# A change to a kernel

A Trainium2 kernel in raw Bass. Each change is traced through the code before it is run; then its result is given, and at the end why.

## The inputs

From the reference program:

~~~python
D_MODEL = 2048
BATCH = 1
SEQ = 256
DEPTH = 2
HEAD_DIM = 128
N_HEADS = D_MODEL // HEAD_DIM
BLOCK = 128
GRID_W = 64
ROW_WIN = 8
COL_WIN = 16
A_HEADS = N_HEADS // 2
B_HEADS = N_HEADS // 2
DIFF_QK_DIM = HEAD_DIM // 2
LAMBDA_INIT = 0.2
C_HEADS = N_HEADS // 2
C_PATTERNS = ((128, 1), (512, 4), (2048, 16))
C_GROUPS = len(C_PATTERNS)
D_HEADS = N_HEADS // 2
D_KV_HEADS = D_HEADS // 4
D_HALF_WINDOW = 128
ROPE_THETA = 500000.0
ROPE_FRACTION = 4
RMS_EPS = 1e-6
NEG_INF = -1e30
EVEN_IN_WIDTHS = (
    A_HEADS * HEAD_DIM, A_HEADS * HEAD_DIM, A_HEADS * HEAD_DIM, A_HEADS * HEAD_DIM,
    B_HEADS * 2 * DIFF_QK_DIM, B_HEADS * 2 * DIFF_QK_DIM, B_HEADS * HEAD_DIM, B_HEADS * HEAD_DIM,
)
EVEN_OUT = A_HEADS * HEAD_DIM + B_HEADS * HEAD_DIM
ODD_OUT = C_HEADS * HEAD_DIM + D_HEADS * HEAD_DIM
kernel_name = "hybrid_natten_diff_dilated_swa_encoder"
_drawn_inputs = setup_inputs
def setup_inputs(seed: int = 0) -> dict:
    key = jax.random.key(seed)
    ks = jax.random.split(key, 16)
    d = D_MODEL
    def nrm(k, shape, scale):
        return jax.random.normal(k, shape, jnp.float32) * scale
    even_in = sum(EVEN_IN_WIDTHS)
    odd_in = sum(ODD_IN_WIDTHS)
    return {
        "x": nrm(ks[0], (BATCH, SEQ, D_MODEL), 1.0),
        "l0_pre_g": 1.0 + nrm(ks[1], (d,), 0.05),
        "l0_w_in": nrm(ks[2], (d, even_in), d ** -0.5),
        "l0_rpb": nrm(ks[3], (A_HEADS, 2 * ROW_WIN - 1, 2 * COL_WIN - 1), 0.5),
        "l0_lam_q1": nrm(ks[4], (DIFF_QK_DIM,), 0.1),
        "l0_lam_k1": nrm(ks[5], (DIFF_QK_DIM,), 0.1),
        "l0_lam_q2": nrm(ks[6], (DIFF_QK_DIM,), 0.1),
        "l0_lam_k2": nrm(ks[7], (DIFF_QK_DIM,), 0.1),
        "l0_subln_g": 1.0 + nrm(ks[8], (HEAD_DIM,), 0.05),
        "l0_w_out": nrm(ks[9], (EVEN_OUT, d), EVEN_OUT ** -0.5),
        "l0_post_g": 1.0 + nrm(ks[10], (d,), 0.05),
        "l1_pre_g": 1.0 + nrm(ks[11], (d,), 0.05),
        "l1_w_in": nrm(ks[12], (d, odd_in), d ** -0.5),
        "l1_sink": nrm(ks[13], (D_HEADS,), 1.0),
        "l1_w_out": nrm(ks[14], (ODD_OUT, d), ODD_OUT ** -0.5),
        "l1_post_g": 1.0 + nrm(ks[15], (d,), 0.05),
    }
def setup_inputs(seed=0):
    import zlib
    import numpy as np
    out = dict(_drawn_inputs(seed))
    spreads = {}
    factors = {'l1_sink': 8.0}
    for name, (base, spread) in spreads.items():
        noise = np.random.default_rng([zlib.crc32(name.encode()), seed]).standard_normal(out[name].shape)
        drawn = base * np.exp(spread * noise) if base else spread * noise
        out[name] = jnp.asarray(drawn.astype(out[name].dtype))
    for name, factor in factors.items():
        out[name] = (out[name] * factor).astype(out[name].dtype)
    return out
~~~

## The kernel

This version passes the check below. Parts that the changes do not touch are left out, as marked.

~~~python
from contextlib import ExitStack
import numpy as np
import concourse.bass as bass
from concourse import mybir
ALU = mybir.AluOpType
ACT = mybir.ActivationFunctionType
AX_X = mybir.AxisListType.X
F32 = mybir.dt.float32
F32R = mybir.dt.float32r
P = 128
SEQ = 256
D_MODEL = 2048
NT = SEQ // P
KT = D_MODEL // P
NB = 512
CK = 4
CHUNKS = KT // CK
HEAD = 128
UH = NB // HEAD
BODY = 3 * CHUNKS
RAW = 4
SPLIT = 3
ROOT = (6, 5)
# ... lines 24 to 31 stand in the diff
GRID_W = 64
ROWS = SEQ // GRID_W
RPB_R, RPB_C = 15, 31
SCALE = HEAD ** -0.5
SCALE_B = (HEAD // 2) ** -0.5
LAMBDA_INIT = 0.2
CREDIT = 1
CREDITED = ("o_full", "o_taken", "probs_turned", "pt_ready", "probs_ready", "unit_done", "o_squared", "roped")
BODIES = (5, 8)
LAYER_CHUNKS = [n * BODY + CHUNKS + OUT_BLOCKS * CHUNKS for n in BODIES]
CHUNK0 = (0, LAYER_CHUNKS[0])
ALL_CHUNKS = sum(LAYER_CHUNKS)
OUT_ORDER = ([(0, c) for c in range(3)] + [(1, c) for c in range(3)] + [(0, 3), (1, 3)]
             + [(2, c) for c in range(4)] + [(3, c) for c in range(4)])
OUT_SET = (1, 2, 0, 1)
START = ((0, 0), (1, 0), (0, 1), (1, 1), (2, 0), (2, 1), (3, 0), (3, 1))
GATE_SLOTS = (0, 1, 3, 5)
TURN_SLOTS = (2, 4, 5, 7)
OUT_SLOTS = tuple(CHUNKS + OUT_ORDER.index((n, 3)) + 1 for n in range(OUT_BLOCKS - 1))
# ... lines 51 to 53 left out
UNITS = (4, 11)
PROJ0 = (0, 3 * BODIES[0] + 1)
PARTS = ((0, 0), (0, 1), (1, 0))
# ... lines 57 to 62 left out
CONST_N = _at
class Unit:
    def __init__(self, kind, layer, body, index, step=0, mask=None):
        self.kind, self.layer, self.mask = kind, layer, mask
        self.step = step
        self.body = body + step
        self.index = index + step
# ... lines 70 to 77 left out
    def at(self, j):
# ... lines 79 to 88 left out
def build(nc, weights, x_turned, x_perm, consts, identity, pre_g, post_g, rpb, lam, subln, sink, out):
    with ExitStack() as ctx:
        def sb(name, shape, dt=F32):
            return ctx.enter_context(nc.sbuf_tensor(name, shape, dt))
        def sem(name):
            return ctx.enter_context(nc.semaphore(name))
        credit = sb("credit", [P, len(CREDITED)])
        raw = sb("raw", [P, RAW, CK * NB])
        w_hi = sb("w_hi", [P, SPLIT, CK * NB], F32R)
        w_lo = sb("w_lo", [P, SPLIT, CK * NB], F32R)
        act_hi = sb("act_hi", [P, KT, SEQ], F32R)
# ... lines 100 to 106 stand in the diff
            pass
        with nc.sbuf_tensor("q_hi", [P, 2, NT * UH, P], F32R) as q_hi:
            pass
        sb("q_room", [P, NT * UH, P], F32R)
        k_hi = sb("k_hi", [P, QUADS, NT * UH * QUAD], F32R)
        with nc.sbuf_tensor("qk_raw", [P, QUADS, 2, NT * UH * QUAD], F32) as qk_raw:
            pass
        qk_low = sb("qk_low", [P, QUADS, 2, NT * UH * QUAD], F32R)
        k_lo = qk_low[:, :, 1, :]
# ... lines 116 to 118 left out
        with nc.sbuf_tensor("lamv", [P, 4, 64], F32) as lamv, nc.sbuf_tensor("lamp", [P, 2, 64], F32) as lamp:
# ... lines 120 to 122 left out
        with nc.sbuf_tensor("shared_k", [P, 2, 2 * SEQ], F32R) as shared_k:
# ... lines 124 to 126 left out
        cst = sb("cst", [P, CONST_N])
        with nc.sbuf_tensor("q_lo", [P, 2, NT * UH, P], F32R) as q_lo:
            pass
        postg = sb("postg", [P, D_MODEL])
# ... lines 131 to 136 left out
        subg = sb("subg", [P, HEAD])
        sinkb = sb("sinkb", [P, 8])
        negsink = sb("negsink", [P, 8])
        pre_ss = sb("pre_ss", [P, NT, 4])
        ones = sb("ones", [P, 1])
        y_ss = sb("y_ss", [P, NT, OUT_BLOCKS])
# ... lines 143 to 148 stand in the diff
        rmax = sb("rmax", [P, 16])
        negm = sb("negm", [P, 16])
        usum = sb("usum", [P, 16])
        sinke = sb("sinke", [P, 16])
        bmax = sb("bmax", [P, 2, NT])
# ... lines 154 to 166 left out
        squares = [unit[:, blk, :, :].rearrange("p t n -> p (t n)") for blk in range(3)] + [
            unit_out[:, :, :].rearrange("p t n -> p (t n)")]
        by_row = scores[:, :, :].rearrange("p a n -> p (a n)")[:, 0:3 * SEQ].rearrange("p (b n) -> p b n", n=SEQ)
        bias_in = mix[:, :, :].rearrange("p t n -> p (t n)")
        bias_a = resid[:, :, :].rearrange("p t n -> p (t n)")
# ... lines 172 to 192 stand in the diff
        x_in = {h: sem(f"x_in{h}") for h in range(2, 2 * CHUNKS)}
        x_new = [sem(f"x_new{t}") for t in range(NT)]
        landed = [sem(f"landed{i}") for i in range(RAW)]
        bias_in_two = [sem(f"bias_in_two{i}") for i in range(UH)]
        def const(name):
            a, n = CONST_COLS[name]
            return cst[:, a:a + n]
# ... lines 200 to 209 left out
        def keys_of(src, j):
            return src.rearrange("p a (t h c) -> p t h a c", t=NT, h=UH)[:, :, j, :, :]
        def by_quads(dst):
            return dst.rearrange("p n (a c) -> p a n c", a=QUADS)
        def raw_quads(blk, rows=slice(0, P)):
            return qk_raw[rows, :, blk, :].rearrange("p a (n c) -> p a n c", c=QUAD)
        def turned_next(layer, u):
            first, end = (0, UNITS[0]) if layer == 0 else (UNITS[0], UNITS[1])
            at = first if u is None else u.index + 1
# ... lines 219 to 224 stand in the diff
        @block.sync
        def _(sp):
            def load_x(h):
                sp.dma_start(xT[:, 2 * h:2 * h + 2, :], x_turned[:, 2 * h:2 * h + 2, :]).then_inc(x_in[h], 16)
            for kt in range(CK):
                sp.dma_start(xT[:, kt, :], x_turned[:, kt, :]).then_inc(x_first[kt], 16)
                sp.dma_start(raw[:, 0, kt * NB:(kt + 1) * NB], weights[0][:, kt * NB:(kt + 1) * NB]).then_inc(
                    (w_first + landed)[kt], 16)
            for c in range(1, RAW):
                sp.dma_start(raw[:, c, :], weights[c]).then_inc(landed[c], 16)
                load_x(2 * c)
                load_x(2 * c + 1)
            def load(at, i=0):
                if at >= ALL_CHUNKS:
                    return
                sp.wait_ge(S["lo_ready"], at + BODY * i - RAW + 1)
                if isinstance(i, int):
                    src = weights[at + BODY * i]
# ... lines 243 to 254 stand in the diff
                sp.dma_start(p_moved[j, :, :, :, 0:n].rearrange("j a k n -> (a k) j n"),
                             p_blocks[:, 0:QUADS * n].rearrange("p (j n) -> p j n", j=QUADS)).then_inc(S["p_out"], 16)
                sp.wait_ge(S["p_out"], 16 * u.plain(j) + 16)
                for quad in range(QUADS):
                    sp.dma_start(probs[quad * QUAD:(quad + 1) * QUAD, j % 2, 0:QUADS * n].rearrange("k (a n) -> k a n", a=QUADS),
                                 p_moved[j, quad, :, :, 0:n].rearrange("a k n -> k a n")).then_inc(S["p_in"], 16)
            for layer in range(2):
                if layer == 0:
                    for at in (RAW, RAW + 1):
                        load(at)
                for u, b, i in loops(sp, layer):
                    for s in range(BODY):
                        if u is not None and u.by_blocks:
# ... lines 268 to 275 stand in the diff
            for t in range(NT):
                for n in range(OUT_BLOCKS):
                    cols = slice(n * NB, (n + 1) * NB)
                    sp.wait_ge(x_new[t], OUT_BLOCKS + n + 1)
                    sp.dma_start(out[t * P:(t + 1) * P, cols], resid[:, t, cols]).then_inc(S["out_sent"], 16)
            sp.wait_ge(S["out_sent"], 16 * NT * OUT_BLOCKS)
        @block.gpsimd
        def _(pool):
            for n, name in enumerate(CREDITED):
                pool.memset(credit[:, n:n + 1], 0.0).then_inc(S[name], CREDIT)
            pool.wait_ge(x_in[2 * CHUNKS - 1], 16)
            pool.dma_start(cst[:, :], consts).then_inc(S["consts_in"], 16)
# ... lines 288 to 291 left out
            for h in range(8):
                for t in range(NT):
                    for half in range(2):
# ... lines 295 to 297 left out
                        at = (h * NT + t) * SEQ
                        pool.dma_start(bias_in[half * 64:half * 64 + 64, at:at + SEQ].rearrange(
                            "p (j k) -> p j k", j=ROWS), src).then_inc(bias_in_two[h // 2], 16)
            def rotate(u, k, blk, cols, group):
# ... lines 302 to 310 left out
                idx = (slice(None),) * 3
                first, second, whole = idx + (slice(0, h),), idx + (slice(h, width),), idx + (slice(0, width),)
                count = 2 * (u.index - 2) + k
                pool.tensor_tensor(rc, v[whole], cos.to_broadcast(shape), ALU.mult).then_inc(S["rope_a"], 1)
                pool.tensor_tensor(rs[first], v[second], sin[first].to_broadcast(shape[:3] + [h]),
                                   ALU.mult).then_inc(S["rope_a"], 1)
                pool.tensor_tensor(rs[second], v[first], sin[second].to_broadcast(shape[:3] + [h]),
# ... lines 318 to 339 stand in the diff
                        pool.dma_start(resid[:, t, :], x_perm[t * P:(t + 1) * P, :]).then_inc(S["resid_in"], 16)
            pool.wait_ge(S["masked"], UH * 10)
            pool.dma_start(postg[:, :], post_g[1].partition_broadcast(P)).then_inc(S["postg_in"], 16)
        @block.tensor
        def _(pe):
            def products(g, buf, places, tiles, first, done=None, lower=None):
                if places[0] == (0, 0):
                    pe.wait_ge(S["lo_ready"], g + 1)
                terms = [(kk, t, act_hi, w) for kk, t in places for w in (w_hi, w_lo)]
                terms += [(kk, t, act_lo, w_hi) for kk, t in places]
                for n, (kk, t, a, w) in enumerate(terms):
                    if lower is not None and n == 2 * len(places):
                        pe.wait_ge(S["turn_taken"], lower)
# ... lines 353 to 364 left out
            def first_products(half):
                pair = (2 * half, 2 * half + 1)
                for kt in pair:
                    pe.wait_ge(S["x_hi"], kt + 1)
                    for w, part in ((w_hi, "hi"), (w_lo, "lo")):
                        if kt < CK - 1:
                            pe.wait_ge(S["first_" + part], kt + 1)
                        else:
                            pe.wait_ge(S[part + "_ready"], 1)
# ... lines 374 to 376 left out
                pe.wait_ge(S["turn_taken"], half + 1)
# ... lines 378 to 381 left out
                if half == 1:
                    m.then_inc(S["chunk_used"], 1)
# ... lines 384 to 396 left out
            def turn(f, srcs):
# ... lines 398 to 401 left out
                m.then_inc(S["turn_full"], 1)
# ... lines 403 to 406 left out
            def turn_mix(layer, c, f):
                if f == 0:
                    pe.wait_ge(S["gate_done"], 4 * layer + c + 1)
# ... lines 410 to 412 left out
            def turn_shared_k(u):
                pe.wait_ge(S["roped"], CREDIT + 2 * (u.index - 2) + 3)
                pe.wait_ge(S["o_taken"], u.head(0))
                for n, (h, t) in enumerate(((0, 0), (0, 1), (1, 0), (1, 1))):
                    m = nc.tensor.transpose(X[:, n * P:(n + 1) * P], unit[:, 2, t, h * HEAD:(h + 1) * HEAD], ident[:, :])
                m.then_inc(S["k_full"], 1)
            def score(u, j):
                if u.kind == "G":
                    pe.wait_ge(S["g_ready"], u.index - 5)
                elif u.kind == "D":
                    pe.wait_ge(S["qk_ready"], 2 * split_units(u) + j // UH + 1)
                    pe.wait_ge(S["k_ready"], 1)
                else:
                    pe.wait_ge(S["qk_ready"], 2 * split_units(u) + 2)
                if j > 0:
                    pe.wait_ge(S["masked"], u.plain(j))
                for t in range(NT):
                    mine = t * UH + j % UH
                    if u.kind == "G":
                        cols = slice(t * P, (t + 1) * P)
# ... lines 433 to 435 left out
                    cols = slice(t * SEQ, (t + 1) * SEQ)
                    for n, (a, b) in enumerate(PARTS):
                        mine_part = (q_hi, q_lo)[a][:, j // UH, mine, :]
                        if u.kind == "D":
                            m = nc.tensor.matmul(Y[:, cols], mine_part,
                                                 shared_k[:, b, j // UH * SEQ:(j // UH + 1) * SEQ],
                                                 start=(n == 0), stop=(n == len(PARTS) - 1))
                        else:
                            m = nc.tensor.matmul(Y[:, cols].rearrange("p (t a c) -> p t a c", t=NT, a=QUADS),
                                                 mine_part, keys_of((k_hi[:, :, :], k_lo)[b], j),
# ... lines 446 to 463 stand in the diff
                pe.wait_ge(S["probs_ready"], u.head(j) + 1)
                if j > 0:
                    pe.wait_ge(S["o_taken"], u.head(j))
                for t in range(NT):
                    for k in range(NT):
                        w, at = SEQ, (t * NT + k) * P
                        m = nc.tensor.transpose(X[:, at:at + P], p[:, t * w + k * P:t * w + (k + 1) * P], ident[:, :])
                m.then_inc(S["probs_turned"], 1)
            def weigh(u, j):
                pe.wait_ge(S["pt_ready"], u.head(j) + 1)
                if j == 0:
                    pe.wait_ge(S["proj_ready"], PROJ0[u.layer] + 3 * u.body)
                col = 2 * HEAD + (j // UH) * HEAD if u.kind == "D" else j * HEAD
                for t in range(NT):
                    if u.kind == "G":
                        m = nc.tensor.matmul(X[:, t * P:(t + 1) * P], pT[:, t * P:(t + 1) * P],
                                             unit[:, 2, t, col:col + HEAD], start=True, stop=True)
                    else:
                        for k in range(NT):
                            m = nc.tensor.matmul(X[:, t * P:(t + 1) * P], pT[:, (t * NT + k) * P:(t * NT + k + 1) * P],
                                                 unit[:, 2, k, col:col + HEAD], start=(k == 0), stop=(k == NT - 1))
                m.then_inc(S["o_full"], 1)
# ... lines 486 to 492 stand in the diff
                for j in u.stages(h, 0):
                    if u.kind == "B":
                        score_map(u, j, 0)
                    else:
                        score(u, j)
                if u.kind == "B":
# ... lines 499 to 504 left out
            for layer in range(2):
                if layer == 1:
                    turn_x(1)
                for u, b, i in loops(pe, layer):
                    for h in range(2 * BODY):
                        s, half = divmod(h, 2)
                        blk, c = divmod(s, CHUNKS)
                        if u is None and h < 8:
                            if layer == 1 and 1 <= h <= 6:
                                turn_x(h + 1)
                            if layer == 1 or h >= 2:
                                pe.wait_ge(S["turn_hi"], turns(16 * layer + h))
# ... lines 517 to 519 left out
                        if c == 0 and half == 0:
                            if u is not None:
                                pe.wait_ge(S["proj_ready"], PROJ0[layer] + 3 * (b + i) + blk - 2)
                            elif layer == 1:
                                pe.wait_ge(S["y_scaled"], (3, 4, 2)[blk])
# ... lines 525 to 534 left out
                B = BODIES[layer]
                g0 = CHUNK0[layer] + BODY * B
                for s in range(CHUNKS + len(OUT_ORDER) - 2):
                    n, c = (-1, s) if s < CHUNKS else OUT_ORDER[s - CHUNKS]
                    tiles = acc[0 if n < 0 else OUT_SET[n]]
                    for half in range(2):
# ... lines 541 to 551 left out
                        if half == 0 and s >= CHUNKS:
                            pe.wait_ge(S["turn_taken"], 16 * layer + 8 + 2 * (c + 1))
# ... lines 554 to 560 left out
                                   first_done=S["tile_done"] if c == CHUNKS - 1 else None)
        @block.scalar
        def _(act):
            def split_hi(at, i=0):
                if at >= ALL_CHUNKS:
                    return
                act.wait_ge(landed[at % RAW], 16 * (at // RAW + 1) + (16 * BODY // RAW) * i)
                if at >= SPLIT:
                    act.wait_ge(S["chunk_used"], at + BODY * i - SPLIT + 1)
                nc.scalar.activation(w_hi[:, at % SPLIT, :], raw[:, at % RAW, :], ACT.Copy).then_inc(S["hi_ready"], 1)
            def take(chunks, blk, dst):
                act.wait_ge(S["chunk_used"], chunks)
                for t in range(NT):
                    m = nc.scalar.activation(dst[:, t, :], acc[blk][t][:, :], ACT.Copy, scale=pre_r[:, t:t + 1])
                m.then_inc(S["proj_ready"], 1)
            def exps(u, j):
                act.wait_ge(S["negm_ready"], u.plain(j) + 1)
                if j >= 2:
                    act.wait_ge(S["probs_turned"], u.head(j) - 1)
                if j == 0:
                    act.wait_ge(S["unit_done"], CREDIT + u.index)
                    act.wait_ge(S["probs_turned"], u.head(0))
# ... lines 583 to 587 left out
                m.then_inc(S["probs_ready"], 1)
# ... lines 589 to 591 left out
            def exps_map(u, j, c):
                act.wait_ge(S[f"map{c}_neg"], u.diff(j) + 1)
                act.wait_ge(S["probs_ready"], u.head(j))
                for t in range(NT):
                    m = nc.scalar.activation(scores[:, c, t * SEQ:(t + 1) * SEQ], bank[1 - c][:, t * SEQ:(t + 1) * SEQ],
                                             ACT.Exp, bias=bneg[:, c, t:t + 1], scale=SCALE_B,
# ... lines 598 to 610 stand in the diff
                else:
                    nc.scalar.activation(by_quads(q_hi[:, 0, :, :]), raw_quads(0), ACT.Copy).then_inc(S["qk_hi"], 1)
# ... lines 613 to 618 stand in the diff
                act.wait_ge(S["o_full"], u.head(j))
                n = NT if u.kind == "G" else NT * NT
                nc.scalar.activation(pT[:, 0:n * P].rearrange("p (n a c) -> p a n c", a=QUADS, c=QUAD),
                                     probs[:, j % 2, 0:n * P].rearrange("p (a n c) -> p a n c", a=QUADS, c=QUAD),
                                     ACT.Copy).then_inc(S["pt_ready"], 1)
            def attention(u, h):
                if u is None:
                    return
# ... lines 627 to 635 stand in the diff
                if u.kind == "B":
                    for j in u.stages(h, 4):
                        act.wait_ge(S["o_full"], u.head(j) + 1)
                        act.wait_ge(S["o_squared"], CREDIT + u.diff(j))
                        if j == 0:
                            act.wait_ge(S["unit_done"], CREDIT + u.index)
# ... lines 642 to 644 left out
                        m.then_inc(S["o_squared"], 1)
# ... lines 646 to 651 left out
                if u.kind == "G" and h == 2 * BODY - 1:
                    act.wait_ge(S["m_diff"], u.index - 5)
                    nc.scalar.activation(wexp[:, :, :], dexp[:, :, :], ACT.Exp).then_inc(S["m_exp"], 1)
            def turned(f, layer):
                if f < 8:
# ... lines 657 to 659 left out
                    m.then_inc(S["turn_hi"], 1)
                    return
                act.wait_ge(S["turn_full"], f + 1 - 8)
                if 16 <= f < 24:
# ... lines 664 to 668 left out
                    m.then_inc(S["turn_hi"], 1)
# ... lines 670 to 678 left out
                m.then_inc(S["turn_hi"], 1)
# ... lines 680 to 687 left out
            def squares_of_new(t):
                if t == 0:
                    act.wait_ge(S["gate_done"], CHUNKS)
# ... lines 691 to 700 left out
            act.wait_ge(S["o_full"], CREDIT)
            nc.scalar.activation(warm[:, :], credit[:, 0:1], ACT.Copy)
            act.wait_ge(S["preg_in"], 16)
            for kt in range(CK):
                act.wait_ge(x_first[kt], 16)
                nc.scalar.activation(act_hi[:, kt, :], xT[:, kt, :], ACT.Copy, scale=preg[:, 0, kt:kt + 1]).then_inc(
                    S["x_hi"], 1)
                act.wait_ge((w_first + landed)[kt], 16)
                nc.scalar.activation(w_hi[:, 0, kt * NB:(kt + 1) * NB], raw[:, 0, kt * NB:(kt + 1) * NB], ACT.Copy).then_inc(
                    S["first_hi" if kt < CK - 1 else "hi_ready"], 1)
            for layer in range(2):
# ... lines 712 to 715 left out
                for u, b, i in loops(act, layer):
                    for s in range(BODY):
                        takes = ({ROOT[layer] + 1: 0, max(ROOT[layer] + 2, 2 * CHUNKS): 1} if u is None else
                                 {0: 2, CHUNKS: 0, 2 * CHUNKS: 1})
                        if s in takes:
                            blk = takes[s]
                            if u is None and blk == 0:
                                act.wait_ge(S["pre_rdy"], layer + 1)
# ... lines 724 to 730 stand in the diff
                        attention(u, 2 * s)
                        if u is None and 1 <= 2 * s + 1 <= 6:
                            turned(16 * layer + 2 * s + 2, layer)
                        split_hi(CHUNK0[layer] + BODY * b + s + 2, i)
                        attention(u, 2 * s + 1)
                        if layer == 0 and u is None and s == 10:
# ... lines 737 to 755 left out
                for s in range(CHUNKS + len(OUT_ORDER)):
                    if s == 0:
                        act.wait_ge(S["o_full"], CREDIT + HEADS[layer])
                        take(g0, 2, unit[:, 2, :, :])
                        if layer == 0:
                            act.wait_ge(S["rs_v"], 1)
                            nc.scalar.activation(bstd[:, :], row_sum[:, 16:32], ACT.Sqrt).then_inc(S["rs_s"], 1)
# ... lines 763 to 769 left out
                        out_squares(OUT_BLOCKS - 1, 0, S["tile_done"], layer + 1)
# ... lines 771 to 775 left out
                    if s in GATE_SLOTS:
# ... lines 777 to 779 left out
                        else:
                            act.wait_ge(S["gate_u"], CHUNKS * layer + c)
                        src = unit_out_flat if c == 3 else unit[:, c, :, :].rearrange("p t n -> p (t n)")
                        if c >= 2:
                            act.wait_ge(S["proj_ready"], PROJ0[layer] + 3 * BODIES[layer] + c - 2)
                        nc.scalar.activation(scores_flat, src, ACT.Tanh, scale=0.5).then_inc(S["tanh_done"], 1)
# ... lines 786 to 792 left out
        def _(dve):
            def split_lo(at, i=0):
                if at >= ALL_CHUNKS:
                    return
                dve.wait_ge(S["hi_ready"], at + BODY * i + 1)
                nc.vector.tensor_tensor(w_lo[:, at % SPLIT, :], raw[:, at % RAW, :],
                                        w_hi[:, at % SPLIT, :].bitcast(F32), ALU.subtract).then_inc(S["lo_ready"], 1)
            def turned(f, layer):
                dve.wait_ge(S["turn_hi"], turns(f))
                if f < 8:
# ... lines 803 to 805 left out
                    m.then_inc(S["turn_taken"], 1)
                    return
                if 16 <= f < 24:
# ... lines 809 to 815 left out
                    m.then_inc(S["turn_taken"], 1)
                    return
                for n in range(2):
                    kt = 2 * (f % 8) + n
                    src, hi, lo = bank[f % 2][:, n * SEQ:(n + 1) * SEQ], act_hi[:, kt, :].bitcast(F32), act_lo[:, kt, :]
                    if layer == 0:
                        m = nc.vector.tensor_tensor(lo.rearrange("p (c b a) -> p c b a", c=4, b=4),
                                                    src.rearrange("p (a b c) -> p c b a", b=4, c=4),
                                                    hi.rearrange("p (c b a) -> p c b a", c=4, b=4), ALU.subtract)
# ... lines 825 to 848 stand in the diff
                        m = nc.vector.tensor_tensor(k_lo, qk_raw[:, :, 1, :], k_hi[:, :, :].bitcast(F32), ALU.subtract)
                    m.then_inc(S["qk_ready"], 1)
            def mask_and_max(u, j):
                w = P if u.kind == "G" else SEQ
                dve.wait_ge(S["s_full"], u.plain(j) + 1)
                if u.kind == "A" and j == 0:
                    dve.wait_ge(S["bias_rdy"], UH)
                dve.wait_ge(S["probs_ready"], u.head(j) - 1 if j else u.head(0))
# ... lines 857 to 861 left out
                else:
                    if u.kind == "A":
                        add = bias_a[:, bass.ds((UH * u.index + j) * NT * SEQ, NT * SEQ)]
                    else:
                        add = const(u.mask)
                    m = nc.vector.scalar_tensor_tensor(dst, Y[:, :], SCALE, add, ALU.mult, ALU.add)
                m.then_inc(S["masked"], 1)
                two = slice(2 * j, 2 * j + 2)
                dve.wait_ge(S["masked"], u.plain(j) + 1)
# ... lines 871 to 906 left out
                nc.vector.tensor_copy(pT[:, :], X[:, :]).then_inc(S["pt_ready"], 1)
# ... lines 908 to 915 left out
            def take_out(u, j):
# ... lines 917 to 926 left out
                if u.kind == "B":
                    dve.wait_ge(S["o_squared"], CREDIT + u.diff(j) + 1)
                    weights_of_d = subg[:, :].unsqueeze(1).to_broadcast([P, NT, HEAD])
                    nc.vector.tensor_tensor(dst, src, weights_of_d, ALU.mult).then_inc(S["o_taken"], 1)
                else:
                    nc.vector.tensor_scalar(dst, src, 1.0, None, ALU.mult).then_inc(S["o_taken"], 1)
            def close(u):
                if u.kind in ("A", "B"):
                    nc.vector.tensor_scalar(row_sum[:, bass.ds(8 * u.index, 8)], usum[:, 0:8], 1.0, None,
                                            ALU.mult).then_inc(S["unit_done"], 1)
                elif u.kind == "W":
                    nc.vector.tensor_scalar(row_sum[:, bass.ds(8 * u.step, 8)], usum[:, 0:8], 1.0, None, ALU.mult)
                    nc.vector.tensor_scalar(cneg[:, bass.ds(u.step, 1), :], negm[:, 0:8].rearrange("p (a n) -> p a n", a=1),
                                            1.0, None, ALU.mult).then_inc(S["unit_done"], 1)
                elif u.kind == "D":
                    dve.wait_ge(S["sink_ready"], 8)
                    nc.vector.tensor_tensor(row_sum[:, 16:32], usum[:, :], sinke[:, :], ALU.add).then_inc(S["unit_done"], 1)
                else:
# ... lines 945 to 950 left out
                    nc.vector.tensor_tensor(dexp[:, 1, :], newneg[:, :], negm[:, 0:8], ALU.subtract).then_inc(S["m_diff"], 1)
# ... lines 952 to 956 left out
                    dve.wait_ge(S["o_taken"], u.head(UH))
# ... lines 958 to 966 left out
                    nc.vector.tensor_tensor(total, total, wsum[:, :], ALU.add)
                    dve.wait_ge(S["m_scaled"], n + 1)
                    for t in range(NT):
                        old = mix[:, t, bass.ds(NB * u.step, NB)]
                        m = nc.vector.tensor_tensor(old, old, unit_out[:, t, :], ALU.add)
                    m.then_inc(S["unit_done"], 1)
# ... lines 973 to 981 stand in the diff
                for j in u.stages(h, u.weighed()):
                    take_out(u, j)
                if u.kind == "B":
                    for j in u.stages(h, 0):
# ... lines 986 to 1001 left out
            def gate(layer, c):
                n = CHUNKS * layer + c
                src = unit_out_flat if c == 3 else unit[:, c, :, :].rearrange("p t n -> p (t n)")
                dve.wait_ge(S["tanh_done"], n + 1)
                if n:
                    dve.wait_ge(S["gate_done"], n)
                nc.vector.scalar_tensor_tensor(probs_flat, scores_flat, 1.0, src, ALU.add, ALU.mult).then_inc(S["gate_u"], 1)
                dve.wait_ge(S["gate_u"], n + 1)
                if (layer, c) in RS_WAITS:
                    dve.wait_ge(S["rs_rdy"], RS_WAITS[layer, c])
# ... lines 1012 to 1017 left out
                m.then_inc(S["gate_done"], 1)
# ... lines 1019 to 1021 left out
            def sum_of_three(layer):
# ... lines 1023 to 1025 left out
                nc.vector.tensor_scalar(var[:, :], ss[:, :], 1.0 / D_MODEL, EPS, ALU.mult, ALU.add).then_inc(S["y_var"], 1)
# ... lines 1027 to 1033 left out
            def new_x(layer, t, blocks):
# ... lines 1035 to 1037 left out
                for n in blocks:
                    cols = slice(n * NB, (n + 1) * NB)
# ... lines 1040 to 1059 left out
            nc.vector.memset(pT[:, 0:P], 0.0).then_inc(S["warm_in"], 1)
            nc.vector.memset(ones[:, :], 1.0).then_inc(S["ones_in"], 1)
            for kt in range(CK):
                cols = slice(kt * NB, (kt + 1) * NB)
                dve.wait_ge(S["first_hi" if kt < CK - 1 else "hi_ready"], kt + 1 if kt < CK - 1 else 1)
                nc.vector.tensor_tensor(w_lo[:, 0, cols], raw[:, 0, cols], w_hi[:, 0, cols].bitcast(F32),
                                        ALU.subtract).then_inc(S["first_lo" if kt < CK - 1 else "lo_ready"], 1)
                dve.wait_ge(S["x_hi"], kt + 1)
                m = nc.vector.scalar_tensor_tensor(act_lo[:, kt, :], xT[:, kt, :], preg[:, 0, kt:kt + 1],
                                                   act_hi[:, kt, :].bitcast(F32), ALU.mult, ALU.subtract)
                if kt % 2 == 1:
                    m.then_inc(S["turn_taken"], 1)
            for layer in range(2):
# ... lines 1073 to 1077 left out
                for u, b, i in loops(dve, layer):
                    for s in range(BODY):
# ... lines 1080 to 1084 left out
                        if u is None and s == ROOT[layer]:
                            if layer == 0:
                                dve.wait_ge(S["row_full"], 1)
# ... lines 1088 to 1093 left out
                            nc.vector.tensor_scalar(var[:, :], total, 1.0 / D_MODEL, EPS, ALU.mult,
                                                    ALU.add).then_inc(S["pre_var"], 1)
                        if u is not None and u.kind != "D":
                            attention(u, 2 * s + 1)
                        if u is None and s == ROOT[layer] + 1:
                            dve.wait_ge(S["pre_std"], layer + 1)
# ... lines 1100 to 1107 stand in the diff
                        if layer == 0 and u is None and s == 10:
                            small_things()
                        if layer == 0 and u is None and s >= BODY - UH:
                            pair = s - (BODY - UH)
                            dve.wait_ge(bias_in_two[pair], 16 * 2 * 2 * NT)
# ... lines 1113 to 1120 left out
                for s in range(CHUNKS + len(OUT_ORDER)):
                    if s == 0:
                        dve.wait_ge(S["unit_done"], CREDIT + UNITS[layer])
# ... lines 1124 to 1129 left out
                        m.then_inc(S["rs_v"], 1)
                        dve.wait_ge(S["rs_v"], layer + 1)
                        nc.vector.reciprocal(row_scale[:, 0:n], row_sum[:, 0:n]).then_inc(S["rs_rdy"], 1)
                    if s == 2 and layer == 0:
                        dve.wait_ge(S["rs_s"], 1)
                        nc.vector.reciprocal(row_scale[:, 16:32], bstd[:, :]).then_inc(S["rs_rdy"], 1)
# ... lines 1136 to 1175 left out
    for layer, (half, order) in enumerate(((8, np.arange(SEQ)), (16, tok))):
# ... lines 1177 to 1201 left out
def kernel(**inputs):
# ... lines 1203 to 1206 left out
    rows = x["x"].reshape(SEQ, D_MODEL)
# ... lines 1208 to 1230 left out
~~~

## The check

Each version is built for the chip and then run in the instruction-level simulator with its race detector on. The run must end, and the outputs must be finite and agree with the reference within bounds. A version can fail by a data race, a semaphore race, a deadlock, NaN or inf, wrong values, a read of memory that it has not written, or a refusal by the build. The simulator fills memory that was never written with NaN and refuses most reads of bytes that still belong to an earlier tile. The race detector takes semaphore waits and drains, with what follows from them, as order. Queue order serves between TensorE's matmuls and transposes, except in the row-tile case below; on another engine it does not order a compute instruction's write after an earlier compute instruction's read, whatever the distance. It also counts as data races, when nothing orders them, two engines on one PSUM bank and 32-partition quadrant, reads included; two matmuls from different row tiles of one tiling mode into one bank and quadrant; and two Pool instructions in which different Q7 cores both read or both write the same 16 partitions, the cores being counted from each operand's start partition. A wait on an engine's compute instruction covers its earlier compute instructions. Most reads of SBUF or PSUM bytes last written under another tensor's name are refused, padding included.

## Change 1, to the kernel above

~~~diff
--- before.py
+++ after.py
@@ -24,8 +24,9 @@
 WARM = 10
 QUAD = 32
 QUADS = P // QUAD
-TURN = 10
-QK_DMAS = 16 * QUADS * QUADS
+TURNS = (6, 10)
+FIRST_TURNS = (8, 10)
+PART_DMAS = 16 * QUADS * QUADS
 NEG = -1.0e30
 EPS = 1e-6
 OUT_BLOCKS = D_MODEL // NB
@@ -100,7 +101,7 @@
         act_lo = sb("act_lo", [P, KT, SEQ], F32R)
         unit = sb("unit", [P, 3, NT, NB])
         mix = sb("mix", [P, NT, D_MODEL])
-        with nc.sbuf_tensor("split_q", [P, 2, 2, NT * UH, P], F32R) as split_q:
+        with nc.sbuf_tensor("both_k", [P, 2, 2, QUADS, NT * UH * QUAD], F32R) as both_k:
             pass
         resid = sb("resid", [P, NT, D_MODEL])
         with nc.sbuf_tensor("g_q", [P, NT * UH, P], F32) as g_q:
@@ -143,6 +144,7 @@
         ss = sb("ss", [P, NT])
         var = sb("var", [P, NT])
         warm = sb("warm", [P, 1])
+        tick = sb("tick", [P, 1])
         std = sb("std", [P, NT])
         pre_r = sb("pre_r", [P, NT])
         post_r = sb("post_r", [P, NT])
@@ -172,21 +174,21 @@
         scores_flat = scores[:, :, :].rearrange("p a n -> p (a n)")
         probs_flat = probs[:, :, :].rearrange("p a n -> p (a n)")
         unit_out_flat = unit_out[:, :, :].rearrange("p t n -> p (t n)")
-        blocks = postg[:, :].rearrange("p (j b n) -> p j b n", j=QUADS, b=2)
+        blocks = [postg[:, at:at + 1024].rearrange("p (j n) -> p j n", j=QUADS) for at in (1024, 0)]
         acc = [[ctx.enter_context(nc.psum_tensor(f"acc{s}_{t}", [P, NB], F32)) for t in range(NT)]
                for s in range(3)]
         bank = [ctx.enter_context(nc.psum_tensor(f"bank_{n}", [P, NB], F32)) for n in ("x", "y")]
         X, Y = bank
         names = ("ident_in consts_in preg_in vecs_in resid_in postg_in out_sent "
                  "x_hi first_hi first_lo warm_in ones_in row_sums row_full hi_ready lo_ready chunk_used tile_done proj_ready roped rope_a "
-                 "turn_full turn_hi turn_taken qk_turned qk_in qk_hi qk_ready k_full k_split k_ready g_ready "
+                 "turn_full turn_hi turn_taken q_turned k_turned q_in k_in qk_hi qk_ready k_full k_split k_ready g_ready "
                  "s_full masked maxed negm_ready probs_ready sink_ready "
                  "map0_full map1_full map0_max map1_max map0_neg map1_neg map0_exp map1_exp b_inv b_w b_scaled "
                  "probs_turned p_out p_in pt_ready o_full o_squared o_taken unit_done "
                  "m_new m_diff m_exp m_wsum m_scaled "
                  "pre_sq pre_sum pre_var pre_std pre_rdy lam_p lam_s lam_e bias_rdy "
                  "y_sq y_scaled y_sum y_var y_std y_rdy "
-                 "rs_v rs_s rs_rdy tanh_done gate_u gate_done q_zeroed").split()
+                 "rs_v rs_s rs_rdy tanh_done gate_u gate_done").split()
         S = {n: sem(n) for n in names}
         x_first = [sem(f"x_first{kt}") for kt in range(CK)]
         w_first = [sem(f"w_first{kt}") for kt in range(CK - 1)]
@@ -219,6 +221,8 @@
             return None if u is not None and (u.kind == "D" or layer == 0 and at == end) else at
         def turns(f):
             return f - 1
+        def hi_count(u):
+            return 2 * split_units(u) + (0 if u.kind == "A" else 2 * (u.index - 2) if u.kind == "B" else 4)
         def split_units(u):
             return u.index - 4 if u.kind == "D" else u.index
         block = ctx.enter_context(nc.Block())
@@ -243,12 +247,6 @@
                 else:
                     src = weights[bass.ds(sp.snap(i * BODY + at), 1)].rearrange("a p n -> p (a n)")
                 sp.dma_start(raw[:, at % RAW, :], src).then_inc(landed[at % RAW], 16)
-            def gather(index):
-                sp.wait_ge(S["qk_turned"], index + 1)
-                for a in range(QUADS):
-                    for j in range(QUADS):
-                        sp.dma_start(qk_raw[j * QUAD:(j + 1) * QUAD, a, :, :], blocks[a * QUAD:(a + 1) * QUAD, j, :, :]).then_inc(
-                            S["qk_in"], 16)
             def move_probs(u, j):
                 n = (NT if u.kind == "G" else NT * NT) * QUAD
                 sp.wait_ge(S["probs_turned"], u.head(j) + 1)
@@ -268,8 +266,6 @@
                             for h in (2 * s, 2 * s + 1):
                                 for j in u.stages(h, 2):
                                     move_probs(u, j)
-                        if s == TURN and turned_next(layer, u) is not None:
-                            gather(turned_next(layer, u))
                         load(CHUNK0[layer] + BODY * b + s + 2 + RAW, i)
                 for s in range(CHUNKS + len(OUT_ORDER)):
                     load(CHUNK0[layer] + BODY * BODIES[layer] + s + 2 + RAW)
@@ -318,22 +314,32 @@
                                    ALU.mult).then_inc(S["rope_a"], 1)
                 pool.wait_ge(S["rope_a"], 3 * count + 3)
                 pool.tensor_tensor(v[whole], rc, rs, ALU.add).then_inc(S["roped"], 1)
+            def gather(index, blk):
+                pool.wait_ge(S[("q", "k")[blk] + "_turned"], index + 1)
+                pool.tensor_tensor(tick[:, :], credit[:, 0:1], credit[:, 1:2], ALU.add)
+                pool.tensor_tensor(tick[:, :], credit[:, 0:1], credit[:, 1:2], ALU.add)
+                for a in range(QUADS):
+                    for j in range(QUADS):
+                        pool.dma_start(qk_raw[j * QUAD:(j + 1) * QUAD, a, blk, :], blocks[blk][a * QUAD:(a + 1) * QUAD, j, :]).then_inc(
+                            S[("q", "k")[blk] + "_in"], 16)
             pool.wait_ge(S["consts_in"], 16)
             for layer in range(2):
                 for u, _, _ in loops(pool, layer):
-                    if u is None or u.kind == "A":
+                    if u is None:
                         continue
-                    turns = ((0, NB), (1, NB), (2, 2 * HEAD)) if u.kind == "D" else ((0, NB), (1, NB))
-                    for k, (blk, cols) in enumerate(turns):
+                    turned = ((0, NB), (1, NB), (2, 2 * HEAD)) if u.kind == "D" else ((0, NB), (1, NB))
+                    for k, (blk, cols) in enumerate(turned):
+                        if u.kind == "A":
+                            gather(u.index, blk)
+                            continue
                         pool.wait_ge(S["proj_ready"], PROJ0[layer] + 3 * u.body - 2 + k)
                         pool.wait_ge(S["roped"], CREDIT + 2 * (u.index - 2) + k)
                         rotate(u, k, blk, cols, HEAD // 2 if layer == 0 else HEAD)
-                    if layer == 0 and u.index == 2:
-                        pool.wait_ge(S["masked"], 2 * UH)
-                        pool.memset(split_q[:, :, :, :, :].rearrange("p c b a n -> p (c b a n)").bitcast(F32), 0.0).then_inc(
-                            S["q_zeroed"], 1)
+                        if blk < 2:
+                            gather(u.index, blk)
                 if layer == 0:
-                    pool.wait_ge(S["qk_in"], QK_DMAS * UNITS[0])
+                    pool.wait_ge(S["q_in"], PART_DMAS * UNITS[0])
+                    pool.wait_ge(S["k_in"], PART_DMAS * UNITS[0])
                     pool.dma_start(postg[:, :], post_g[0].partition_broadcast(P)).then_inc(S["postg_in"], 16)
                     pool.wait_ge(S["map1_full"], 2 * UH)
                     for t in range(NT):
@@ -446,18 +452,18 @@
                                                  start=(n == 0), stop=(n == len(PARTS) - 1))
                 m.then_inc(S["s_full"], 1)
             def score_map(u, j, c):
+                pe.wait_ge(S["qk_ready"], 2 * split_units(u) + c + 1)
                 if c == 0:
-                    pe.wait_ge(S["qk_ready"], 2 * split_units(u) + 2)
                     if j > 0:
                         pe.wait_ge(S["map0_exp"], u.diff(j))
                 else:
                     if j > 0:
                         pe.wait_ge(S["o_taken"], u.head(j))
                 for t in range(NT):
-                    for n, (a, b) in enumerate(PARTS):
+                    for part in range(2):
                         m = nc.tensor.matmul((Y, X)[c][:, t * SEQ:(t + 1) * SEQ].rearrange("p (t a c) -> p t a c", t=NT, a=QUADS),
-                                             split_q[:, c, a, t * UH + j, :],
-                                             keys_of((k_hi[:, :, :], k_lo)[b], j), start=(n == 0), stop=(n == len(PARTS) - 1))
+                                             q_hi[:, c, t * UH + j, :], keys_of(both_k[:, c, part, :, :], j),
+                                             start=(part == 0), stop=(part == 1))
                 m.then_inc(S[f"map{c}_full"], 1)
             def turn_probs(u, j):
                 p = probs[:, j % 2, :]
@@ -486,7 +492,7 @@
             def attention(u, h):
                 if u is None:
                     return
-                if u.kind == "D" and h == 4:
+                if u.kind == "D" and h == 3:
                     turn_shared_k(u)
                 for j in u.stages(h, u.weighed()):
                     weigh(u, j)
@@ -598,13 +604,16 @@
                                              accum_out=bsum[:, c, t:t + 1])
                 m.then_inc(S[f"map{c}_exp"], 1)
             def split_qk_hi(u):
-                act.wait_ge(S["qk_in"], QK_DMAS * u.index + QK_DMAS)
+                act.wait_ge(S["q_in"], PART_DMAS * u.index + PART_DMAS)
+                if u.kind != "A" and u.kind != "W":
+                    act.wait_ge(S["k_in"], PART_DMAS * u.index + PART_DMAS)
                 if u.kind == "B":
-                    act.wait_ge(S["q_zeroed"], 1)
                     for c in range(2):
-                        rows = slice(64 * c, 64 * c + 64)
-                        m = nc.scalar.activation(by_quads(split_q[rows, c, 0, :, :]), raw_quads(0, rows), ACT.Copy)
-                    m.then_inc(S["qk_hi"], 1)
+                        mine, other = (slice(64 * r, 64 * r + 64) for r in (c, 1 - c))
+                        nc.scalar.activation(by_quads(q_hi[mine, c, :, :]), raw_quads(0, mine), ACT.Copy).then_inc(S["qk_hi"], 1)
+                        nc.scalar.activation(both_k[other, c, 0, :, :], qk_raw[mine, :, 1, :], ACT.Copy)
+                        nc.scalar.activation(both_k[mine, c, 0, :, :], qk_raw[mine, :, 1, :], ACT.Copy).then_inc(S["qk_hi"], 1)
+                    return
                 elif u.kind == "G":
                     nc.scalar.activation(by_quads(g_q[:, :, :]), raw_quads(0), ACT.Copy).then_inc(S["g_ready"], 1)
                     return
@@ -613,6 +622,7 @@
                 if u.kind == "D":
                     nc.scalar.activation(by_quads(q_hi[:, 1, :, :]), raw_quads(1), ACT.Copy).then_inc(S["qk_hi"], 1)
                 else:
+                    act.wait_ge(S["k_in"], PART_DMAS * u.index + PART_DMAS)
                     nc.scalar.activation(k_hi[:, :, :], qk_raw[:, :, 1, :], ACT.Copy).then_inc(S["qk_hi"], 1)
             def order_pT(u, j):
                 act.wait_ge(S["p_in"], 16 * QUADS * u.plain(j) + 16 * QUADS)
@@ -627,9 +637,9 @@
                 if u.by_blocks:
                     for j in u.stages(h, 6):
                         order_pT(u, j)
-                if h == 2:
+                if h == (1 if u.kind in ("B", "D") else 2):
                     split_qk_hi(u)
-                if h == 4 and u.kind == "D":
+                if h == 3 and u.kind == "D":
                     act.wait_ge(S["k_full"], 1)
                     act.wait_ge(S["unit_done"], CREDIT + u.index)
                     nc.scalar.activation(shared_k[:, 0, :], X[:, :], ACT.Copy).then_inc(S["k_split"], 1)
@@ -724,7 +734,7 @@
                             if u is not None and s == 0:
                                 act.wait_ge(S["o_full"], u.head(0))
                             if u is not None and s > 0:
-                                act.wait_ge(S["qk_turned"], u.index + 1)
+                                act.wait_ge(S[("q", "k")[blk] + "_turned"], u.index + 1)
                             take(CHUNK0[layer] + BODY * (b + i) + (blk + 1) % 3 * CHUNKS, blk, unit[:, blk, :, :])
                         if u is None and 1 <= 2 * s <= 6:
                             turned(16 * layer + 2 * s + 1, layer)
@@ -825,24 +835,29 @@
                     else:
                         m = nc.vector.tensor_tensor(lo, src, hi, ALU.subtract)
                 m.then_inc(S["turn_taken"], 1)
-            def turn_qk(layer, index):
+            def turn_part(layer, index, blk):
                 if layer == 0 and index < 2:
-                    dve.wait_ge(S["proj_ready"], PROJ0[0] + 3 * index + 2)
-                else:
-                    dve.wait_ge(S["roped"], CREDIT + 2 * (index - 2) + 2)
+                    dve.wait_ge(S["proj_ready"], PROJ0[0] + 3 * index + 1 + blk)
+                else:
+                    dve.wait_ge(S["roped"], CREDIT + 2 * (index - 2) + 1 + blk)
+                nc.vector.transpose(blocks[blk][:, :, :].rearrange("p j (n c) -> p j n c", c=QUAD),
+                                    unit[:, blk, :, :].rearrange("p t (h j c) -> p j (t h) c", j=QUADS, c=QUAD)).then_inc(
+                    S[("q", "k")[blk] + "_turned"], 1)
+            def split_both_lo(u, c):
+                mine, other = (slice(64 * r, 64 * r + 64) for r in (c, 1 - c))
+                dve.wait_ge(S["qk_hi"], hi_count(u) + 2 * c + 1)
+                nc.vector.tensor_tensor(by_quads(q_hi[other, c, :, :]), raw_quads(0, mine),
+                                        by_quads(q_hi[mine, c, :, :].bitcast(F32)), ALU.subtract)
+                dve.wait_ge(S["qk_hi"], hi_count(u) + 2 * c + 2)
+                for rows in (other, mine):
+                    m = nc.vector.tensor_tensor(both_k[rows, c, 1, :, :], qk_raw[mine, :, 1, :],
+                                                both_k[mine, c, 0, :, :].bitcast(F32), ALU.subtract)
+                m.then_inc(S["qk_ready"], 1)
+            def split_qk_lo(u):
+                dve.wait_ge(S["k_in"], PART_DMAS * u.index + PART_DMAS)
                 for blk in range(2):
-                    m = nc.vector.transpose(blocks[:, :, blk, :].rearrange("p j (n c) -> p j n c", c=QUAD),
-                                            unit[:, blk, :, :].rearrange("p t (h j c) -> p j (t h) c", j=QUADS, c=QUAD))
-                m.then_inc(S["qk_turned"], 1)
-            def split_qk_lo(u):
-                for blk in range(2):
-                    dve.wait_ge(S["qk_hi"], 2 * split_units(u) + blk + 1)
-                    if u.kind == "B" and blk == 0:
-                        for c in range(2):
-                            rows = slice(64 * c, 64 * c + 64)
-                            m = nc.vector.tensor_tensor(by_quads(split_q[rows, c, 1, :, :]), raw_quads(0, rows),
-                                                        by_quads(split_q[rows, c, 0, :, :].bitcast(F32)), ALU.subtract)
-                    elif blk == 0 or u.kind == "D":
+                    dve.wait_ge(S["qk_hi"], hi_count(u) + blk + 1)
+                    if blk == 0 or u.kind == "D":
                         m = nc.vector.tensor_tensor(by_quads(q_lo[:, blk, :, :]), raw_quads(blk),
                                                     by_quads(q_hi[:, blk, :, :].bitcast(F32)), ALU.subtract)
                     else:
@@ -973,9 +988,11 @@
             def attention(u, h):
                 if u is None:
                     return
-                if h == 3 and u.kind != "G":
+                if u.kind == "B" and h in (2, 3):
+                    split_both_lo(u, h - 2)
+                if h == (2 if u.kind == "D" else 3) and u.kind not in ("B", "G"):
                     split_qk_lo(u)
-                if h == 4 and u.kind == "D":
+                if h == 3 and u.kind == "D":
                     dve.wait_ge(S["k_split"], 1)
                     nc.vector.tensor_tensor(shared_k[:, 1, :], X[:, :], shared_k[:, 0, :].bitcast(F32), ALU.subtract).then_inc(
                         S["k_ready"], 1)
@@ -1100,8 +1117,9 @@
                             nc.vector.reciprocal(pre_r[:, :], std[:, :]).then_inc(S["pre_rdy"], 1)
                         if u is None and 1 <= 2 * s + 1 <= 6:
                             turned(16 * layer + 2 * s + 2, layer)
-                        if s == TURN and turned_next(layer, u) is not None:
-                            turn_qk(layer, turned_next(layer, u))
+                        at = FIRST_TURNS if u is None else TURNS
+                        if s in at and turned_next(layer, u) is not None:
+                            turn_part(layer, turned_next(layer, u), at.index(s))
                         split_lo(CHUNK0[layer] + BODY * b + s + 2, i)
                         if u is not None and u.kind == "D":
                             attention(u, 2 * s + 1)
~~~

### Trace

1. The diff, in order.
- `TURN`/`QK_DMAS` become `TURNS=(6,10)`, `FIRST_TURNS=(8,10)` and `PART_DMAS=256`.
- `both_k` replaces `split_q` in the bytes `resid` takes next.
- `tick` [P,1] is new.
- `blocks` becomes two halves of `postg`: q at 1024, k at 0.
- `qk_turned`/`qk_in` become `q_`/`k_` pairs, and `q_zeroed` goes.
- `hi_count` is new.
- The gather moves from SP to Pool, after two `tick` adds.
- `score_map` does two matmuls on `q_hi[:, c]` and `both_k`.
- The D turn moves to h=3.
- Act and DVE splits, DVE `turn_part` and the take waits follow.

2. Sizes and overlays. `both_k` is 2·2·4·256·4 = 16384 B, as `split_q` was (2·2·8·128·4) and as `resid` is. `q_hi` (8192 B) lies over `q_room` (4096) plus `k_hi` (4096), so `q_hi[:,1]` is `k_hi`'s bytes. `q_lo` (8192) lies over `postg`, so q's block is `q_lo[:,1]` and k's block is `q_lo[:,0]`. `qk_low` lies over `qk_raw`. Only `tick` is new space.

3. Arithmetic of the B maps. For c=0, rows 0–63 of `q_hi[:,0]` get hi(q) from Act and rows 64–127 get q−hi from DVE, both from raw rows 0–63. `both_k[:,0,0]` holds hi(k) in both halves, and part 1 holds k−hi in both. Two K=128 matmuls sum (q_hi+q_lo)·k_hi + (q_hi+q_lo)·k_lo. c=1 mirrors this. Every row of each operand has a writer under its own name, so the removed zeroing leaves no unwritten or stale rows.

4. Operand legality. In `split_both_lo` both inputs start at `mine`, and only the output starts at `other`. The Trainium skill's VectorE page makes the hang depend on two SBUF inputs starting in different quadrants; here they share one. Shapes agree: 64×4×8×32 for q, 64×4×256 for k.

5. `qk_hi` counts. Units 0 and 1 (A) give 2 each; units 2 and 3 (B) give 4 each. `hi_count`: A 0, 2; B index 2: 4+0 = 4; B index 3: 6+2 = 8; W index 4: 8+4 = 12; D index 10: 2·6+4 = 16, and 12 plus two W units is 16. The second `both_k` copy in each c carries no increment, but the third does and follows it. `qk_ready` gets one per c, so `2 * split_units(u) + c + 1` matches.

6. `proj_ready` counts. The None body of layer 0 takes q at s=7 and k at s=8, making 1 and 2. Unit 0 takes v at s=0 (3), q at s=4 (4) and k at s=8 (5). `3 * index + 1 + blk` gives 1, 2 and then 4, 5. The turns at 8/10 and 6/10 come later in issue than those takes.

7. Can Pool now block in a circle? For index 2 it rotates q once `proj_ready` is 7, then waits `q_turned` ≥ 3. DVE at s=6 of unit 1 waits `roped` CREDIT+1, which that rotation posts. Only then does Pool wait for k's projection (8), which Act takes at s=8 after `k_turned` ≥ 2 from the earlier body. DVE then wants CREDIT+2 at s=10. The sequence advances. D's third rotation follows its k gather, whose turn happened in unit 9's body, before PE's h=3 wait.

8. Could `turn_part` overwrite a block still being gathered? DVE in unit u has waited `qk_hi`, after Act's `q_in`; for A, W and D it waits `k_in` itself, and for B Act waited `k_in`. Both precede s=6. For G, DVE gets there through `s_full`, from PE, which waited `g_ready`; the unit schedule is left out, but a first score of G before h=12 suffices.

9. Does the earlier q turn hit live `q_lo`? At s=6 it writes `q_lo[:,1]`, which only D uses, and D has no next unit. k's turn, over `q_lo[:,0]`, stays at s=10, where the old turn was. In the other direction, A's `q_lo[:,0]` write destroys k's block; `dve.wait_ge(S["k_in"], ...)` at the head of `split_qk_lo` prevents that before the gather ends.

10. `qk_raw` overwrites. The q gather for the next unit writes blk 0, last read by the Act and DVE splits; `q_turned` comes from DVE after its final `qk_hi` wait, and in a G unit, which DVE does not split, after `s_full`, as in step 8. For blk 1, also `k_lo` under PE, the time is again s=10. The new gathers rewrite each whole half under `qk_raw`.

11. Act writes `both_k` for unit 2 over `bias_a`. Removed wait: `masked` ≥ 2·UH on Pool. Act has run `exps` for unit 1, j=3, waiting `negm_ready`, which DVE posts after its `masked` wait. The last bias read is therefore ordered. The refill of `resid` still waits `map1_full` ≥ 8, after all PE reads of `both_k`.

12. `q_hi[:,1]` over `k_hi` at unit 2: PE's last read precedes `s_full`, then `negm_ready`, then Act. DVE's own earlier `k_hi` read precedes its later write through the `qk_hi` wait. For c=0, `score_map` waits only the first `qk_ready`; prior readers of bank Y on Act finished before `split_qk_hi`, and those on DVE before its split.

13. DMA counts. 16 DMAs by 16 is 256 per part. Act waits for the full total, and a later part starts only after a turn ordered behind that wait, so no partial sum from the next unit can satisfy it. Pool's end waits are 1024 each, all four units, before `postg` is loaded.

14. The `tick` adds read `credit` columns 0 and 1, memset by Pool at the start, and write `tick` twice with no wait between. Both start at partition 0, so each Q7 core keeps its own partitions and nobody reads `tick`. The stated write-after-read rule has no read of `tick` to act on. The repeated write is the least certain spot, as is the read of `credit[:,1:2]` long after its memset.

15. D at h=3: PE turns into X after `roped` and `o_taken`; Act reads X after `k_full` and posts `k_split`; DVE then reads X. DVE's `split_qk_lo` at h=2 needs only Act's h=1. No engine waits on a later stage of its own.

16. Weighing. Counts, overlays and removed waits all close on printed lines. The riskiest data access is the k block under `q_lo[:,0]`, closed by the added `k_in` wait; the remaining doubt is the detector's view of `tick`. The forecast is a pass.

Verdict before the run: it passes the check (chance of passing: 72 in 100).

### Result

The version failed with a data race.

~~~text
RaceCondition: Single-core race (core 0)
READ(credit) without proper synchronization with prior op WRITE(credit) which is Pool instruction #6, but this READ is only synchronized with Pool instructions through #5.
Prior Instruction I-910 :  PL Memset out=[dt.float32@credit_set+1:[[8, 128], [1, 1]]] mode=Const constant=0  update:S[o_taken]++1
Current Instruction I-956 :  PL TensorTensor wait:S[q_turned]>=1 out=[dt.float32@tick_set:[[1, 128], [1, 1]]] in=[dt.float32@credit_set:[[8, 128], [1, 1]], dt.float32@credit_set+1:[[8, 128], [1, 1]]] op=AluOpType.add 
~~~

## Trying a fix

Step 14 named the read of `credit[:,1:2]` as an uncertain spot, and it is the fault: I-956, a `tick` add in `gather` waiting `q_turned` >= 1, reads `credit_set+1`, written by Pool memset #6 (I-910, which posts `o_taken`), while its known order ends at #5, the `o_full` memset of column 0.

~~~diff
--- before.py
+++ after.py
@@ -317,6 +317,6 @@
             def gather(index, blk):
                 pool.wait_ge(S[("q", "k")[blk] + "_turned"], index + 1)
-                pool.tensor_tensor(tick[:, :], credit[:, 0:1], credit[:, 1:2], ALU.add)
-                pool.tensor_tensor(tick[:, :], credit[:, 0:1], credit[:, 1:2], ALU.add)
+                pool.tensor_tensor(tick[:, :], credit[:, 0:1], credit[:, 0:1], ALU.add)
+                pool.tensor_tensor(tick[:, :], credit[:, 0:1], credit[:, 0:1], ALU.add)
                 for a in range(QUADS):
                     for j in range(QUADS):
~~~

Both adds now read only column 0. Act waits `o_full` before its warm copy, and that order reaches Pool through `q_turned`, which the message confirms through #5. Later gathers keep that knowledge. No count, wait or byte changes. The repeated write of `tick` remains; the stated rule names only a write after a read and different Q7 cores, so it probably stands. A race in the moved gathers or `both_k` could still have been hidden behind this first stop. Chance of passing: 72 in 100.

The patched version failed with a data race.

~~~text
RaceCondition: Single-core race (core 0)
WRITE(tick) without proper synchronization with prior op WRITE(tick) which is Pool instruction #50, but this WRITE is only synchronized with Pool instructions through #5.
Prior Instruction I-956 :  PL TensorTensor wait:S[q_turned]>=1 out=[dt.float32@tick_set:[[1, 128], [1, 1]]] in=[dt.float32@credit_set:[[8, 128], [1, 1]], dt.float32@credit_set:[[8, 128], [1, 1]]] op=AluOpType.add 
Current Instruction I-957 :  PL TensorTensor out=[dt.float32@tick_set:[[1, 128], [1, 1]]] in=[dt.float32@credit_set:[[8, 128], [1, 1]], dt.float32@credit_set:[[8, 128], [1, 1]]] op=AluOpType.add 
~~~

### A second try, on top of the first

The first fault is gone: I-956 now reads only column 0 and passes. The race on `tick` that it hid shows next, the repeated write which step 14 also doubted. I-957, the second add of `gather`, writes `tick` over I-956, Pool instruction #50, while its known order reaches only #5. Neither add posts a semaphore and no wait stands between them, and Pool's queue order does not serve. The first forecast was wrong to take the stated rule as sparing this. Change 1 put both adds there. Each gather also overwrites the `tick` of the gather before it, and the DMA increments of `q_in` and `k_in` are not the adds' own. A repair that keeps the adds writing the same bytes of `tick` has to order every add behind the previous one, inside a gather and between gathers. A count awaited after each add covers both.

~~~diff
--- before.py
+++ after.py
@@ -189,5 +189,5 @@
                  "pre_sq pre_sum pre_var pre_std pre_rdy lam_p lam_s lam_e bias_rdy "
                  "y_sq y_scaled y_sum y_var y_std y_rdy "
-                 "rs_v rs_s rs_rdy tanh_done gate_u gate_done").split()
+                 "rs_v rs_s rs_rdy tanh_done gate_u gate_done ticked").split()
         S = {n: sem(n) for n in names}
         x_first = [sem(f"x_first{kt}") for kt in range(CK)]
@@ -315,8 +315,10 @@
                 pool.wait_ge(S["rope_a"], 3 * count + 3)
                 pool.tensor_tensor(v[whole], rc, rs, ALU.add).then_inc(S["roped"], 1)
-            def gather(index, blk):
+            def gather(u, blk):
+                index = u.index
                 pool.wait_ge(S[("q", "k")[blk] + "_turned"], index + 1)
-                pool.tensor_tensor(tick[:, :], credit[:, 0:1], credit[:, 0:1], ALU.add)
-                pool.tensor_tensor(tick[:, :], credit[:, 0:1], credit[:, 0:1], ALU.add)
+                for n in range(2):
+                    pool.tensor_tensor(tick[:, :], credit[:, 0:1], credit[:, 0:1], ALU.add).then_inc(S["ticked"], 1)
+                    pool.wait_ge(S["ticked"], 4 * u.index + 2 * blk + n + 1)
                 for a in range(QUADS):
                     for j in range(QUADS):
@@ -331,5 +333,5 @@
                     for k, (blk, cols) in enumerate(turned):
                         if u.kind == "A":
-                            gather(u.index, blk)
+                            gather(u, blk)
                             continue
                         pool.wait_ge(S["proj_ready"], PROJ0[layer] + 3 * u.body - 2 + k)
@@ -337,5 +339,5 @@
                         rotate(u, k, blk, cols, HEAD // 2 if layer == 0 else HEAD)
                         if blk < 2:
-                            gather(u.index, blk)
+                            gather(u, blk)
                 if layer == 0:
                     pool.wait_ge(S["q_in"], PART_DMAS * UNITS[0])
~~~

Each unit gathers q and then k with two adds each, so `ticked` rises by 4 per unit and the waits ask for 4·index + 2·blk + 1 and + 2, which holds for units 0 to 10 taken in order. Only Pool posts it, so no circle arises. The wait after the last add orders the next gather too. One more semaphore is needed. The remaining risk is a later race in the gathers or `both_k`, which neither run has reached. Chance of passing: 71 in 100.

The patched version passed the check.

The pass confirms that awaited `ticked` counts order both writes of a gather; by the same counts, each gather's first add follows the last add of the one before. The patched version was not run on a chip. The patch cures the fault and keeps both adds, but the wait after the second add also stands ahead of the 16 DMAs, which do not touch `tick`. The same wait placed before the next gather's first add would order `tick` too. As nothing reads `tick`, the added order changes no output.

## Why change 1 failed

The deciding rule comes from the check and the messages: waits and drains make order, while among compute instructions queue order serves only between TensorE's matmuls and transposes, except in the row-tile case. It takes in a read after a write and a write after a write on Pool, even where each Q7 core stays on its own partitions.

Before the change neither pair existed. The printed read of `credit` was Act's, of column 0, right after `act.wait_ge(S["o_full"], CREDIT)`, and `tick` was not there. `rotate`, the older Pool work, waits on `rope_a` before it reads its products and on `roped` before it starts again.

On a chip only the checker objects (not run). `tick` is new in this change and nothing reads it, so a stale value reaches no output. Both instructions also start at partition 0, and the Trainium skill's tensor engine page calls GPSIMD strict FIFO per Q7 core.

The trace in hindsight. Step 14 reached both spots and let them go. It answered them with "each Q7 core keeps its own partitions and nobody reads `tick`". That speaks to harm on a chip, not to what the detector counts as order. It took the rule about a write after an earlier read as the whole rule, and did not ask which wait covers a read after a write, or a write after a write, on Pool. It also named "the read of `credit[:,1:2]` long after its memset" as uncertain, though distance is no order.

The printed code decides both: each memset raises its own semaphore, the first A gather waits only for `q_turned`, and neither add raised anything that a wait could name.

Step 16 then weighed this as a doubt about `tick` and forecast a pass. Its claim that all closes on printed lines also goes too far, since step 8 rests for G on a unit schedule that is left out. The counts recounted in steps 2, 5, 6 and 13 stand, though step 5 misnames the copies: each c has two `both_k` copies, of which the first carries no increment and the second does. The patched version needed no change to them.

To carry over. When a change adds an instruction, on Pool or any engine but TensorE, that reads or overwrites bytes an earlier instruction of the same engine wrote, or overwrites bytes it read, name the wait or drain that covers the earlier instruction. A wait on a later compute instruction of that engine covers an earlier compute instruction too. Here a semaphore raised by the memset one column before does not cover the next column, however much later the read comes, and two adds in a row into the same bytes of one tile need a wait or a drain between them.
